# A change to a kernel

A Trainium2 kernel in Tile. Each change is traced through the code before it is run; then its result is given, and at the end why.

## The inputs

From the reference program:

~~~python
D_MODEL = 1024
BATCH = 1
SEQ = 256
DEPTH = 2
GRID_W = 64
CTX_LEN = 256
N_ADA = 9
FFN_DIM = 2816
RMS_EPS = 1e-6
ROPE_THETA = 10000.0
Q_BLOCK = 128
MLA_HEADS = 8
MLA_NOPE = 64
MLA_ROPE = 32
MLA_V = 64
MLA_Q_LORA = 256
MLA_KV_LORA = 128
MLA_SCALE = (MLA_NOPE + MLA_ROPE) ** -0.5
GLA_HEADS = 4
GLA_DK = 64
GLA_DV = 128
GLA_GATE_RANK = 16
GLA_GATE_TEMP = 16.0
GLA_CHUNK = 64
GQA_HEADS = 8
GQA_KV_HEADS = 2
GQA_HEAD_DIM = 64
GQA_SCALE = GQA_HEAD_DIM ** -0.5
HY_WIDTH = 512
HY_ORDER = 2
HY_SHORT = 3
HY_BANDS = 16
HY_EMB = 2 * HY_BANDS + 1
HY_HIDDEN = 64
HY_SIN_FREQ = 1.0
HY_DECAY_TARGET = 1e-2
HY_SHORT_DECAY_PCT = 0.3
HY_LONG_DECAY_PCT = 1.5
HY_FILTER_OUT_STD = 0.01
N_BRANCH = 4
BRANCH_WIDTH = 512
P_IN = sum(IN_SIZES)
kernel_name = "hybrid_parallel_mla_gla_gqa_hyena_dit_block"
~~~

The reference program's inputs, by name, type and shape:

~~~text
x: float32 [1, 256, 1024]
c: float32 [1, 1024]
ctx: float32 [1, 256, 1024]
c_ctx: float32 [1024]
ada_w: float32 [2, 1024, 9216]
ada_b: float32 [2, 9216]
norm_g: float32 [2, 3, 1024]
ffn_w_gate: float32 [2, 2, 1024, 2816]
ffn_w_up: float32 [2, 2, 1024, 2816]
ffn_w_down: float32 [2, 2, 2816, 1024]
w_in: float32 [2, 1024, 8384]
mla_q_norm_g: float32 [2, 256]
mla_w_uq: float32 [2, 256, 768]
mla_kv_norm_g: float32 [2, 128]
mla_w_ukv: float32 [2, 128, 1024]
gla_w_gate: float32 [2, 2, 16, 256]
gla_b_gate: float32 [2, 2, 256]
gla_norm_g: float32 [2, 128]
gqa_q_norm_g: float32 [2, 64]
gqa_k_norm_g: float32 [2, 64]
hy_sconv_w: float32 [2, 3, 1536]
hy_sconv_b: float32 [2, 1536]
hy_filt_w1: float32 [2, 33, 64]
hy_filt_b1: float32 [2, 64]
hy_filt_w2: float32 [2, 64, 64]
hy_filt_b2: float32 [2, 64]
hy_filt_w3: float32 [2, 64, 2048]
hy_filt_bias: float32 [2, 2, 512]
w_branch: float32 [2, 4, 512, 1024]
w_out: float32 [2, 1024, 1024]
final_g: float32 [1024]
~~~

## The kernel

This version passes the check below. Parts that the changes do not touch are left out, as marked.

~~~python
import math
from contextlib import ExitStack
import numpy as np
import concourse.bass as bass
import concourse.tile as tile
from concourse import mybir
F32 = mybir.dt.float32
F32R = mybir.dt.float32r
I32 = mybir.dt.int32
AF = mybir.ActivationFunctionType
ALU = mybir.AluOpType
AX = mybir.AxisListType
PSUM = bass.MemoryType.PSUM
P = 128
D = 1024
KD = 8
L = 256
NT = 512
DEPTH = 2
FFN = 2816
KF = FFN // P
EPS = 1e-6
PAIRS = ((0, 2), (1, 3), (4, 5), (6, 8), (7, 9), (10, 11), (12, 14), (13, 15), (16, 17))
GROUPS = ((0, 8), (8, 16), (16, 22))
VEC = {}
_o = 0
for _n, _w in (("norm_g", DEPTH * 3 * KD), ("ada_b", DEPTH * 72), ("final_g", KD), ("q_g", DEPTH * 2),
               ("kv_g", DEPTH), ("gla_b", DEPTH * 4), ("gla_g", DEPTH), ("sw", DEPTH * 36), ("sb", DEPTH * 12),
               ("hb", DEPTH * 2)):
    VEC[_n] = (_o, _w)
    _o += _w
NVEC = _o
TAB = {}
_o = 0
for _n, _w in (("kcos", 64), ("ksin", 64), ("spec", 2)):
    TAB[_n] = (_o, _w)
    _o += _w
NTAB = _o
SIZES = (256, 128, 32, 256, 256, 512, 32, 512, 512, 128, 128, 1536, 4096)
OFF = np.concatenate([[0], np.cumsum(SIZES)])
(O_CQ, O_CKV, O_KR, O_BQ, O_BK, O_BV, O_LR, O_OG, O_GQ, O_GK, O_GV, O_DP, O_GATE, _) = [int(v) for v in OFF]
AHEAD = 200
FIRST = 100
NF = 4
SHARE_W = 1
PHASES = {"first": {"fh": 11, "fl": 9, "hp": 8, "aw": 6, "ft": 5},
          "ffn": {"fh": 16, "fl": 10, "aw": 8},
          "mix": {"y": 8, "o": 16, "p": 11, "g": 10},
          "end": {"o": 12},
          "end1": {"mp": 9, "mg": 8, "qp": 9, "qg": 7},
          "end2": {"p": 11, "y": 4, "Yh": 4, "Yl": 4, "lv": 6, "lg": 4}}
SHARE = {"first": {"x": "v"},
         "ffn": {"x": "v"},
         "mix": {k: v for v, ks in (("v", "x hv mv lv"), ("p", "hp hH mp qp lp yh"), ("g", "hg mg qg lg yl"),
                                    ("y", "Yh Yl")) for k in ks.split()},
         "end": {"x": "v", "hv": "v", "mv": "v", "hg": "v", "hp": "p", "hH": "p", "yh": "p"}}
HEAD = 5
TM = ("ck", "vr", "cq", "gq0", "gq1", "bv0", "bv1", "og0", "og1")
MLA_SCALE = 96 ** -0.5
GQA_SCALE = 64 ** -0.5
def axial(dim):
    half = dim // 4
    freqs = (np.float32(10000.0) ** (-np.arange(half, dtype=np.float32) / np.float32(half))).astype(np.float32)
    t = np.arange(L)
    cs, sn = [], []
    for pos in (t // 64, t % 64):
        ang = pos.astype(np.float32)[:, None] * freqs[None, :]
        c, s = np.cos(ang).astype(np.float32), np.sin(ang).astype(np.float32)
        cs += [c, c]
        sn += [-s, s]
    return np.concatenate(cs, 1), np.concatenate(sn, 1)
def swap_cols(dim):
    half = dim // 4
    i = np.arange(dim)
    return np.where(i % (2 * half) < half, i + half, i - half)
def tables():
    T = {}
    tab = np.zeros((P, NTAB), np.float32)
    def put(n, a):
        o, w = TAB[n]
        tab[:, o:o + w] = a.reshape(P, w)
# ... lines 82 to 84 left out
    T["mtab"] = np.concatenate([np.tile(c.T, (4, 1)), np.tile(s.T, (4, 1))], 1)
    c, s = axial(64)
    T["gtab"] = np.stack([c, s]).reshape(2, 2, P, 64).transpose(2, 0, 1, 3).reshape(P, 256)
    sc = np.ones((P, NT), np.float32)
    sc[:64, 0::64] = 0.0
    sc[64:, 63::64] = 0.0
# ... lines 91 to 99 left out
    t = np.arange(L)
    ang = 2 * np.pi * ((t[:, None] * t[None, :]) % 512) / 512
    fre, fim = np.cos(ang), -np.sin(ang)
    ifim = fim.copy()
# ... lines 104 to 107 left out
    f = np.linspace(1e-4, 15, 16, dtype=np.float32)
    fw = w[:, None] * f[None, :]
    T["feat"] = np.concatenate([tl[:, None], np.cos(fw), -np.sin(fw)], -1).T
    dl = np.abs(np.linspace(math.log(1e-2) / 1.5, math.log(1e-2) / 0.3, 512, dtype=np.float32))
    wf = np.exp(-tl[:, None] * dl[None, :]).astype(np.float32)
    T["win"] = wf.reshape(2, P, 512)
    return T
def pack(inp):
    g = {k: np.asarray(v) for k, v in inp.items()}
    A = {}
    A["xT"] = np.concatenate([g["x"][0], g["ctx"][0]], 0).T.reshape(KD, P, NT)
    A["cc"] = np.stack([g["c"][0], g["c_ctx"]], -1).reshape(KD, P, 2).transpose(1, 0, 2)
    aw = g["ada_w"].reshape(DEPTH, KD, P, 18, 512)[:, :, :, np.array(PAIRS)]
    A["ada"] = aw.transpose(0, 3, 1, 2, 4, 5).reshape(DEPTH, 9, KD, P, 1024)
    gu = np.stack([g["ffn_w_gate"], g["ffn_w_up"]], 2)
    A["gu"] = (gu.reshape(DEPTH, 2, 2, KD, P, KF, P).transpose(0, 1, 5, 2, 4, 3, 6)
# ... lines 124 to 127 left out
    def put(n, a):
        o, w = VEC[n]
        v[:, o:o + w] = a.reshape(P, w)
# ... lines 131 to 155 left out
    def tiles(o, n, m=P):
        return (wi[..., o:o + n].reshape(DEPTH, KD, P, n // m, m).transpose(0, 3, 2, 1, 4)
                .reshape(DEPTH, n // m, P, KD * m))
# ... lines 159 to 182 left out
class Net:
    def __init__(self, ctx, tc, A, out):
        self.tc, self.nc, self.A, self.out = tc, tc.nc, A, out
        pool = lambda n, b, **k: ctx.enter_context(tc.tile_pool(name=n, bufs=b, **k))
# ... lines 187 to 202 left out
    def phase(self, name, sub=None):
        self.scopes[1].close()
        if sub is None:
            self.scopes[0].close()
            self.base = dict(self.fixed)
        self.pools = self.base if sub is None else dict(self.base)
        for k, b in PHASES[sub or name].items():
            self.pools[k] = self.scopes[sub is not None].enter_context(
                self.tc.tile_pool(name=f"{sub or name}_{k}", bufs=b, reuse_waits="tile"))
        self.lane = SHARE[name]
    def psa(self, i, name="acc"):
        return self.acc[i].tile([P, 512], F32, tag=f"acc{i}", name=name)
    def pss(self, name="S"):
        return self.sps.tile([P, 512], F32, tag="S", name=name)
    def pst(self, name="T"):
        return self.tps.tile([P, 512], F32, tag="T", name=name)
    def tl(self, kind, name, n=512, dt=F32):
        kind = self.lane.get(kind, kind)
        if kind not in self.pools:
            k = ("lr", "wlg", "scan", "mask", "F", "Bm", "STl", "STc").index(name)
            return self.up.tile([P, n], dt, tag=f"ul{k}", name=name)
        return self.pools[kind].tile([P, n], dt, tag=kind, name=name)
    def pair(self, kind, name, n=512, kind2=None):
        if n <= 256:
            x = self.tl(kind, name, 512, F32R)
            return x[:, :n], x[:, 256:256 + n]
        return self.tl(kind, name, n, F32R), self.tl(kind2 or kind, name, n, F32R)
    def packed(self, kind, name, n, count):
        q = 512 // n
        x = [self.tl(kind, name) for _ in range(count // q)]
        return [x[i // q][:, i % q * n:i % q * n + n] for i in range(count)]
    def t(self, name="t", dt=F32):
        return self.tl("t", name, 512, dt)
    def ld(self, tile, src):
        self.nc.sync.dma_start(out=tile, in_=src)
        return tile
    def first(self):
        return self.tc.high_priority(offset=AHEAD)
    def mm(self, out, l, r, start, stop):
        self.nc.tensor.matmul(out, l, r, start=start, stop=stop)
    def mm3(self, out, w, x, start, stop):
        self.mm(out, w[0], x[0], start, False)
        self.mm(out, w[0], x[1], False, False)
        self.mm(out, w[1], x[0], False, stop)
    def two(self, h, l, src, eng=None):
        self.nc.scalar.copy(h, src)
        (eng or self.nc.vector).tensor_sub(l, src, h)
    def two_scaled(self, h, l, src, sc):
        self.nc.scalar.activation(h, src, AF.Identity, scale=sc)
        self.nc.vector.scalar_tensor_tensor(out=l, in0=src, scalar=sc, in1=h, op0=ALU.mult, op1=ALU.subtract)
    def raw(self, ap, n, rows=P):
        r = self.wr.tile([P, 1024], F32, tag="wr", name="wr")
        self.nc.sync.dma_start(out=r[:rows, :n], in_=ap)
        return r
    def weights(self, ap, n, rows=P, piece=512):
        with self.tc.high_priority(offset=-self.ahead):
            return self.pieces(self.raw(ap, n, rows), n, rows, min(piece, n))
    def pieces(self, r, n, rows, piece):
        parts = []
        for o in range(0, n, piece):
            m = min(piece, n - o)
            h = self.wh.tile([P, 512], F32R, tag="wh", name="wh")
            l = self.wl.tile([P, 512], F32R, tag="wl", name="wl")
            self.piece += 1
            eng = self.nc.gpsimd if self.share and self.piece % self.share == 0 else None
            self.two(h[:rows, :m], l[:rows, :m], r[:rows, o:o + m], eng)
            parts.append((h, l))
        def at(c, m):
            h, l = parts[c // piece]
            c %= piece
            return h[:rows, c:c + m], l[:rows, c:c + m]
        return at
    def tr(self, out, src):
        p = src.shape[0]
        self.nc.tensor.transpose(out, src, self.ident[:p, :p])
    def tiny(self, name, n=16, dt=F32):
        return self.sm.tile([P, 16], dt, tag=name, name=name)[:, :n]
    def rsqrt(self, out, ss, n, scale):
        nc = self.nc
        v, vh, y, a = (self.tiny(x, n) for x in ("rs_v", "rs_vh", "rs_y", "rs_a"))
        i = self.tiny("rs_i", n, I32)
        nc.vector.tensor_scalar(out=v, in0=ss, scalar1=scale, scalar2=EPS, op0=ALU.mult, op1=ALU.add)
        nc.vector.tensor_single_scalar(i, v.bitcast(I32), 1, op=ALU.arith_shift_right)
        nc.vector.tensor_scalar(out=y.bitcast(I32), in0=i, scalar1=-1.0, scalar2=float(0x5f3759df),
                                op0=ALU.mult, op1=ALU.add)
        nc.vector.tensor_scalar_mul(vh, v, -0.5)
        for it in range(3):
            nc.vector.tensor_mul(a, y, y)
            nc.vector.tensor_mul(a, a, vh)
            nc.vector.scalar_tensor_tensor(out=out if it == 2 else y, in0=a, scalar=1.5, in1=y,
                                           op0=ALU.add, op1=ALU.mult)
    def load(self):
        nc, A, c = self.nc, self.A, self.const
        def ld(name, shape, src, dt=F32):
            t = c.tile(shape, dt, name=name)
            nc.sync.dma_start(out=t, in_=src)
            return t
        cc = ld("cc", [P, KD, 2], A["cc"])
        vec = ld("vec", [P, NVEC], A["vec"])
        self.v = {n: vec[:, o:o + w] for n, (o, w) in VEC.items()}
        self.ident = ld("ident", [P, P], A["ident"])
        tab = ld("tab", [P, NTAB], A["tab"])
        self.tab = {n: tab[:, o:o + w] for n, (o, w) in TAB.items()}
        self.ones = c.tile([P, 1], F32, name="ones")
        nc.vector.memset(self.ones, 1.0)
        cs = c.tile([P, KD, 32], F32, name="cs")
        nc.vector.memset(cs, 0.0)
        th = c.tile([P, KD, 2], F32, name="th")
        nc.scalar.activation(th, cc, AF.Tanh, scale=0.5)
        nc.vector.tensor_scalar(out=th, in0=th, scalar1=1.0, scalar2=0.5, op0=ALU.add, op1=ALU.mult)
        nc.vector.tensor_mul(cs[:, :, 0:2], th, cc)
        self.cs = cs
        self.xd = [self.dram.tile([KD, P, NT], F32, name=f"xd{l}") for l in range(DEPTH)]
        self.sp = {}
        self.hs = self.dram.tile([DEPTH, 2, 5, P, 512], F32, name="hs")
    def load_x(self, src, n=NT):
        self.x = []
        for k in range(KD):
            t = self.tl("x", "x")
            self.nc.sync.dma_start(out=t[:, :n], in_=src[k][:, :n])
            self.x.append(t)
    def ada(self, l, i):
        nc = self.nc
        if l not in self.mod:
            self.mod[l] = self.const.tile([P, 72, 2], F32, name=f"mod{l}")
        ps = self.pss("ada")
        n0, n1 = PAIRS[i]
        for k in range(KD):
            src = self.A["ada"][l, i, k]
            w = self.ld(self.tl("aw", "aw", 1024), src)
            w = [w[:, :512], w[:, 512:]]
            for e in range(2):
                r = 32 * (2 * (k % 2) + e)
                self.mm(ps[r:r + 32, :], self.cs[:, k, :], w[e], k < 2, k >= KD - 2)
        ev = self.t("adaev")
        nc.scalar.copy(ev, ps)
        T = self.pst("adaT")
        for q in range(4):
            self.tr(T[:, P * q:P * q + P], ev[:, P * q:P * q + P])
        T5 = T.rearrange("p (q e n z) -> p n q z e", q=4, e=2, n=2)
        w = 4 * (n1 - n0)
        dst = self.mod[l][:, 4 * n0:4 * n0 + 2 * w, :].rearrange("p (n q) s -> p n q s", n=2)
        bias = self.v["ada_b"][:, l * 72 + 4 * n0:l * 72 + 4 * n0 + 2 * w].rearrange("p (n q) -> p n q", n=2)
        r = self.sm.tile([P, 2, 4, 2], F32, tag="adar", name="adar")
        for e in range(2):
            nc.vector.tensor_reduce(out=r[:, e], in_=T5[:, e, :, 0:2, :], axis=AX.X, op=ALU.add)
            nc.vector.tensor_add(dst[:, e, :4, :], r[:, e], bias[:, e, :4].unsqueeze(2).to_broadcast([P, 4, 2]))
    def gain(self, l, i):
        t = self.sm.tile([P, KD, 2], F32, tag="G", name="G")
        g = self.v["norm_g"][:, (l * 3 + i) * KD:(l * 3 + i + 1) * KD]
        sc = self.mod[l][:, (3 * i + 1) * KD:(3 * i + 2) * KD, :]
        self.nc.vector.scalar_tensor_tensor(out=t, in0=sc, scalar=1.0, in1=g.unsqueeze(2).to_broadcast([P, KD, 2]),
                                            op0=ALU.add, op1=ALU.mult)
        return t, self.mod[l][:, 3 * i * KD:(3 * i + 1) * KD, :]
    def gate(self, l, i, f):
        t = self.sm.tile([P, KD, 2], F32, tag="gt", name="gt")
        self.nc.vector.tensor_scalar_mul(t, self.mod[l][:, (3 * i + 2) * KD:(3 * i + 3) * KD, :], f)
        return t
    def norm(self, G, sh, n, spill=None, split=False):
        nc = self.nc
        nt = n // P
        acc = self.t("nacc")
        st = self.pst("st")
        for k in range(KD):
            if spill is not None:
                nc.sync.dma_start(out=spill[k][:, :n], in_=self.x[k][:, :n])
            if k == 0:
                nc.scalar.activation(acc[:, :n], self.x[k][:, :n], AF.Square)
                continue
            sq = self.t("sq")
            nc.scalar.activation(sq[:, :n], self.x[k][:, :n], AF.Square)
            if k < KD - 1:
                nc.gpsimd.tensor_add(acc[:, :n], acc[:, :n], sq[:, :n])
        for src, last in ((acc, False), (sq, True)):
            for t in range(nt):
                self.mm(st[:, t:t + 1], src[:, t * P:t * P + P], self.ones, not last and t == 0, last and t == nt - 1)
        rs = self.tiny("rs", nt)
        self.rsqrt(rs, st[:, :nt], nt, 1.0 / D)
        B = self.pst("B")
        for t in range(nt):
            self.tr(B[:, t * P:t * P + P], rs[:, t:t + 1].to_broadcast([P, P]))
        if sh is None:
            for k in range(KD):
                o = self.t("fo")
                nc.vector.scalar_tensor_tensor(out=o[:, :n], in0=self.x[k][:, :n], scalar=G[:, k:k + 1],
                                               in1=B[:, :n], op0=ALU.mult, op1=ALU.mult)
                nc.sync.dma_start(out=self.out[k], in_=o[:, :n])
            return None
        u = []
        for k in range(KD):
            tmp = self.t("utmp")
            a = self.up.tile([P, 512], F32R, tag=f"uh{k}", name="uh")
            b = self.up.tile([P, 512], F32R, tag=f"ul{k}", name="ul")
            for s in range(n // L):
                c = slice(s * L, s * L + L)
                h, lo = ((a, b)[s][:, :L], (a, b)[s][:, L:]) if split else (a[:, c], b[:, c])
                nc.vector.scalar_tensor_tensor(out=tmp[:, c], in0=self.x[k][:, c], scalar=G[:, k, s:s + 1],
                                               in1=B[:, c], op0=ALU.mult, op1=ALU.mult)
                nc.scalar.activation(h, tmp[:, c], AF.Identity, bias=sh[:, k, s:s + 1], scale=1.0)
                nc.vector.scalar_tensor_tensor(out=lo, in0=tmp[:, c], scalar=sh[:, k, s:s + 1],
                                               in1=h, op0=ALU.add, op1=ALU.subtract)
            u.append((a, b))
        if not split:
            return lambda k, c0, c1: (u[k][0][:, c0:c1], u[k][1][:, c0:c1])
        def at(k, c0, c1):
            x, o = u[k][c0 // L], c0 // L * L
            return x[:, c0 - o:c1 - o], x[:, L + c0 - o:L + c1 - o]
        at.step = L
        return at
    def fm(self, p, w, u, n, m=P):
        q = min(n, getattr(u, "step", n))
        for c in range(0, n, q):
            for k in range(KD):
                self.mm3(p[:m, c:c + q], w(k * m, m), u(k, c, c + q), k == 0, k == KD - 1)
    def tm(self, ap, u, toks):
        ps = [self.psa(0, "tm") for _ in toks[::2]]
        for c in range(2):
            w = self.weights(ap[c], 1024)
            for t in toks:
                for j in range(4):
                    k = 4 * c + j
                    out = ps[t // 2][:, t % 2 * 256:t % 2 * 256 + 256]
                    self.mm3(out, u(k, t * P, t * P + P), w(j * 256, 256),
                             k == 0 and t % 2 == 0, k == KD - 1 and t % 2 == 1)
            if c == 0:
                yield
        return ps
    def ffn(self, l, f, u, n, gt, filler=()):
        nc, A = self.nc, self.A
        filler = list(filler)
        for g0, g1 in GROUPS:
            hs = []
            for j in range(g0, g1):
                ps = []
                for e in range(2):
                    w = self.weights(A["gu"][l, f, j, e], 1024)
                    p = self.psa(e, "gu")
                    self.fm(p, w, u, n)
                    ps.append(p)
                t = self.t("ft")
                nc.scalar.activation(t[:, :n], ps[0][:, :n], AF.Tanh, scale=0.5)
                nc.vector.scalar_tensor_tensor(out=t[:, :n], in0=t[:, :n], scalar=1.0, in1=ps[0][:, :n],
                                               op0=ALU.add, op1=ALU.mult)
                nc.vector.tensor_mul(t[:, :n], t[:, :n], ps[1][:, :n])
                h, lo = self.pair("fh", "hh", n, "fl")
                self.two(h[:, :n], lo[:, :n], t[:, :n])
                hs.append((h, lo))
                for _ in range(2 if j < 8 else 1):
                    if filler:
                        filler.pop(0)()
            if gt.__class__ is tuple:
                gt = self.gate(*gt)
            q = g1 - g0
            for m in range(KD):
                w = self.weights(A["dn"][l, f, m, :, g0 * P:g1 * P], q * P)
                p = self.psa(m % 2, "dn")
                for j in range(q):
                    self.mm3(p[:, :n], w(j * P, P), (hs[j][0][:, :n], hs[j][1][:, :n]),
                             j == 0, j == q - 1)
                self.resid(p, m, n, gt)
    def resid(self, p, m, n, gt):
        for s in range(n // L):
            c = slice(s * L, s * L + L)
            self.nc.vector.scalar_tensor_tensor(out=self.x[m][:, c], in0=p[:, c], scalar=gt[:, m, s:s + 1],
                                                in1=self.x[m][:, c], op0=ALU.mult, op1=ALU.add)
    def spill(self, l, key, i, n=512):
        t = self.tl("m", key)
        return t, lambda: self.nc.sync.dma_start(out=self.sp[l, key][i][:, :n], in_=t[:, :n])
    def prep(self, l, u, nq):
        nc, A = self.nc, self.A
        n = nq * P
        copies = (nc.scalar.copy, nc.vector.tensor_copy)
        for key in TM + ("bq", "bk"):
            self.sp[l, key] = self.dram.tile([2, P, 512], F32, name=f"sp_{key}{l}")
        for i, key in enumerate(TM):
            toks = range(nq if key in ("cq", "gq0", "gq1", "og0", "og1") else 4)
            if key == "og0":
                for kk, m, sc in (("bk", NT, 1.0), ("bq", n, 0.125)):
                    for c in range(2):
                        p = self.psa(0, kk)
                        self.fm(p, self.weights(A["w_" + kk][l, c], 1024), u, m)
                        x, put = self.spill(l, kk, c, m)
                        nc.scalar.activation(x[:, :m], p[:, :m], AF.Copy, scale=sc)
                        put()
                        yield
            ps = yield from self.tm(A["w_tm"][l, i], u, toks)
            for b, p in enumerate(ps):
                x, put = self.spill(l, key, b)
                if key in ("og0", "og1"):
                    nc.scalar.activation(x, p, AF.Tanh, scale=0.5)
                    nc.vector.scalar_tensor_tensor(out=x, in0=x, scalar=1.0, in1=p, op0=ALU.add, op1=ALU.mult)
                else:
                    copies[b % 2](x, p)
                put()
            yield
    def softmax(self, S, nk, scale):
        nc = self.nc
        mx, nb, rs, ri = (self.tiny(x, 1) for x in ("sx_m", "sx_b", "sx_s", "sx_r"))
        nc.vector.reduce_max(out=mx, in_=S[:, :nk], axis=AX.X)
        nc.vector.tensor_scalar_mul(nb, mx, -scale)
        p = self.t("P")
        nc.scalar.activation(p[:, :nk], S[:, :nk], AF.Exp, bias=nb, scale=scale, accum_out=rs)
        nc.vector.reciprocal(ri, rs)
        nc.vector.tensor_scalar_mul(p[:, :nk], p[:, :nk], ri)
        return p
    def attend(self, kind, heads, score, v, scale, s, dst):
# ... lines 509 to 512 left out
        for j in range(2):
            pt = [self.tl(kind, "pt") for _ in range(nkt // 2)]
            for i in range(2):
                S = self.pss("S")
                score(j, 2 * s + i, S[:, :nkt * P], slice(k0 * P, NT))
                p = self.softmax(S, nkt * P, scale)
                T = self.pst("PT")
                for kt in range(nkt):
# ... lines 521 to 526 left out
        O = self.pst("O")
# ... lines 528 to 546 left out
    def mla(self, l, nq, out):
        nc, A = self.nc, self.A
# ... lines 549 to 554 left out
        qtab = self.ld(self.tl("mp", "qtab"), A["mtab"])
        ss = self.tiny("m_ss", 8)
        if nq < 4:
            nc.vector.memset(ss, 1.0)
        for t in range(4):
            j = self.t("junk")
            if t < nq:
                nc.scalar.activation(j[:, :256], cqs[t], AF.Square, scale=1.0 / 16, accum_out=ss[:, t:t + 1])
            nc.scalar.activation(j[:, 256:384], cks[t], AF.Square, scale=1.0 / 16, accum_out=ss[:, 4 + t:5 + t])
        nc.vector.tensor_scalar_mul(ss[:, 4:8], ss[:, 4:8], 2.0)
        rs = self.tiny("m_rs", 8)
        self.rsqrt(rs, ss, 8, 1.0)
        krp = self.tl("mg", "krp")
        for t in range(4):
            if t < nq:
                nc.vector.tensor_scalar_mul(cqs[t], cqs[t], rs[:, t:t + 1])
            nc.scalar.activation(cks[t], cks[t], AF.Copy, scale=rs[:, 4 + t:5 + t])
            kr, o = part("vr", t, 128, 32), krp[:, 96 * t + 64:96 * t + 96]
            nc.gpsimd.memset(krp[:, 96 * t:96 * t + 64], 0.0)
            if t < 2:
                b = self.sm.tile([P, 64], F32, tag="krb", name="krb")
# ... lines 576 to 584 left out
        for k in (2, 3, 0, 1):
            T = self.pst("aT")
            w = n if k < 2 else NT
            for t in range(w // P):
                c = slice(t * P, t * P + P)
# ... lines 590 to 599 left out
            else:
                self.two(kb[0][0][64:96], kb[0][1][64:96], T[64:96])
                for i in (1, 2):
                    for e in range(2):
                        nc.gpsimd.tensor_copy(kb[i][e][64:96], kb[0][e][64:96])
        yield
        w = self.weights(A["w_uv"][l], 512)
# ... lines 607 to 630 left out
        for hp in range(4):
# ... lines 632 to 635 left out
            for j in range(2):
# ... lines 637 to 645 left out
                r = rot[h // 4][32 * (h % 4):32 * (h % 4) + 32]
                nc.gpsimd.tensor_copy(qh[64:96, :L], r[:, :L])
                nc.gpsimd.tensor_copy(ql[64:96, :L], r[:, L:])
                qs.append((qh, ql))
            yield
            def score(j, t, S, keys):
                c = slice(t * P, t * P + P)
                self.mm3(S, (qs[j][0][:96, c], qs[j][1][:96, c]), (ks[j][0][:96, keys], ks[j][1][:96, keys]), True, True)
# ... lines 654 to 659 left out
    def gqa(self, l, nq, out):
        nc, A = self.nc, self.A
# ... lines 662 to 672 left out
        def rope(o, src, e, t, heads):
            w = heads * 64
            o3, s3 = (x.rearrange("p (h d) -> p h d", h=heads) for x in (o, src))
            if t >= 2:
                nc.vector.tensor_mul(o3, s3, gv[:, 128 * e:128 * e + 64].unsqueeze(1).to_broadcast([P, heads, 64]))
                return
            b = self.t("rpb")
            nc.vector.tensor_mul(o3, s3, gt[:, e, 0, t].unsqueeze(1).to_broadcast([P, heads, 64]))
            self.swapmul(b[:, :w], src, gt[:, e, 1, t], heads, 16)
            nc.gpsimd.tensor_add(o, o, b[:, :w])
        def normed(x, heads):
            w = heads * 64
            sq = self.t("gsq")
            nc.scalar.activation(sq[:, :w], x, AF.Square)
            ss, rs = self.tiny("g_ss", heads), self.tiny("g_rs", heads)
            nc.vector.tensor_reduce(out=ss, in_=sq[:, :w].rearrange("p (h d) -> p h d", h=heads), axis=AX.X, op=ALU.add)
            self.rsqrt(rs, ss, heads, 1.0 / 64)
            x3 = x.rearrange("p (h d) -> p h d", h=heads)
            nc.vector.tensor_mul(x3, x3, rs.unsqueeze(2).to_broadcast([P, heads, 64]))
            return x
        gval = [self.ld(self.tl("qp", "gval"), self.sp[l, "vr"][b]) for b in range(2)]
        kr = self.tl("qg", "kr")
        for b in range(2):
            k = self.ld(self.tl("qg", "gk"), self.sp[l, "ck"][b])
            x = self.t("gkn")[:, :256]
            nc.gpsimd.tensor_copy(x.rearrange("p (t d) -> p t d", t=2),
                                  k.rearrange("p (t d) -> p t d", t=2)[:, :, :P])
            normed(x, 4)
# ... lines 701 to 703 left out
        T = self.pst("kT")
# ... lines 705 to 723 left out
        for hp in range(4):
            T = self.pst("qT")
# ... lines 726 to 733 left out
            def score(j, t, S, keys):
                c = slice(t * P, t * P + P)
                self.mm(S, qs[j][:, c], ks[kv][0][:, keys], True, False)
                self.mm(S, qs[j][:, c], ks[kv][1][:, keys], False, True)
            dst = self.pair("o", "oc", n)
# ... lines 739 to 744 left out
    def gla(self, l, nq, out):
        nc, A = self.nc, self.A
# ... lines 747 to 749 left out
        T = pst("lrT")
# ... lines 751 to 763 left out
        FB = [self.tl("lp", "F"), self.tl("lp", "Bm")]
# ... lines 765 to 769 left out
        for h in range(4):
# ... lines 771 to 781 left out
            nc.scalar.activation(a, a, AF.Exp, scale=-1.0)
            nc.scalar.activation(a, a, AF.Ln, bias=1.0)
            nc.vector.tensor_scalar(out=la, in0=pre, scalar1=b, scalar2=0.0, op0=ALU.add, op1=ALU.min)
            nc.vector.tensor_sub(la, la, a)
            bc, dk = a, la
            nc.vector.tensor_tensor_scan(out=bc[:64], data0=sc[:64], data1=la[:64], initial=0.0,
                                         op0=ALU.mult, op1=ALU.add)
            nc.vector.tensor_tensor_scan(out=bc[64:, ::-1], data0=sc[64:, ::-1], data1=la[64:, ::-1], initial=0.0,
                                         op0=ALU.mult, op1=ALU.add)
            b3 = bc.rearrange("p (c t) -> p c t", t=64)
            e1 = self.t("e1")
            eL = self.tiny("eL", 8)
            for e, last in ((0, 63), (1, 0)):
                q = slice(64 * e, 64 * e + 64)
                bl = b3[q, :, last:last + 1]
                nc.vector.tensor_sub(dk[q].rearrange("p (c t) -> p c t", t=64), b3[q], bl.to_broadcast([64, 8, 64]))
                nc.scalar.activation(eL[q], b3[q, :, last], AF.Exp, scale=1.0 / 16)
            nc.scalar.activation(dk, dk, AF.Exp, scale=-1.0 / 16)
            nc.scalar.activation(e1[:, :n], bc[:, :n], AF.Exp, scale=1.0 / 16)
            ki = bc
            nc.scalar.activation(ki[:, :n], bc[:, :n], AF.Exp, scale=-1.0 / 16)
            nc.vector.tensor_mul(qd[:, :n], qd[:, :n], e1[:, :n])
            nc.vector.tensor_mul(ki[:, :n], kd[:, :n], ki[:, :n])
            nc.vector.tensor_mul(kd, kd, dk)
            yield
            for e in range(2):
                X = pss("AT")
# ... lines 809 to 815 left out
            AT = self.tl("lg", "ATs")
            nc.gpsimd.tensor_add(AT[:, :n], FB[0][:, :n], FB[1][:, :n])
            T = pst("keT")
            for t in range(4):
# ... lines 820 to 822 left out
            U = [pss("U0"), pst("U1")]
# ... lines 824 to 827 left out
            ST = [self.tl("lp", "STl"), self.tl("lp", "STc")]
            state = lambda c: ST[c // 4][:, (c % 4) * P:(c % 4) * P + P]
            for q, order in ((slice(0, 64), (4, 5, 6, 7, 0, 1, 2, 3)), (slice(64, 128), (7, 6, 5, 4, 3, 2, 1, 0))):
                if nq == 4:
                    nc.vector.memset(state(order[0])[q], 0.0)
                for i in range(7):
# ... lines 834 to 837 left out
                    else:
                        nc.vector.scalar_tensor_tensor(out=state(d)[q], in0=state(c)[q], scalar=eL[q, c:c + 1], in1=up,
                                                       op0=ALU.mult, op1=ALU.add)
            yield
            O = pst("Og")
            for t in range(nq):
                c = slice(t * P, t * P + P)
                self.mm(O[:, c], AT[:, c], v(t, h), True, False)
                for e in range(2):
                    ch = 2 * t + e
                    self.mm(O[64 * e:64 * e + 64, c], qd[:, ch * 64:ch * 64 + 64], state(ch), False, True)
            z = self.t("z")
            z3 = z[:, :n].rearrange("p (t d) -> p t d", d=P)
            nc.scalar.activation(z[:, :n], O[:, :n], AF.Square)
            ss, rs = self.tiny("l_ss", nq), self.tiny("l_rs", nq)
            nc.vector.tensor_reduce(out=ss, in_=z3, axis=AX.X, op=ALU.add)
            self.rsqrt(rs, ss, nq, 1.0 / P)
            for t in range(nq):
                c = slice(t * P, t * P + P)
                nc.vector.scalar_tensor_tensor(out=z[:, c], in0=O[:, c], scalar=rs[:, t:t + 1],
                                               in1=sg(t, h), op0=ALU.mult, op1=ALU.mult)
            T = pst("obT")
            for t in range(nq):
# ... lines 861 to 865 left out
    def dft(self, n):
        f = []
        for i in range(n):
            r = self.raw(self.A["dft"][i], 512)
            h, l = self.tl("hp", "dfth", 512, F32R), self.tl("hp", "dftl", 512, F32R)
            self.two(h, l, r[:, :512])
            f.append((h, l))
        return f
    def ft(self, name):
        return self.tl("ft", name) if self.early else self.t(name)
    def fps(self, i, name):
        return self.psa(i, name) if self.early else (self.pss, self.pst)[i](name)
    def sin(self, out, ps, b):
        nc = self.nc
        a, k = self.ft("sa"), self.ft("sk")
        A, K = a[:64, :L], k[:64, :L]
        nc.vector.tensor_scalar(out=A, in0=ps, scalar1=b, scalar2=None, op0=ALU.add)
        nc.vector.tensor_scalar(out=K, in0=A, scalar1=float(0.5 / math.pi), scalar2=12582912.0, op0=ALU.mult, op1=ALU.add)
        nc.vector.tensor_scalar(out=K, in0=K, scalar1=-12582912.0, scalar2=None, op0=ALU.add)
        for c in (6.28125, 0.0019350051879882812, 3.0199159819567e-07):
            nc.vector.scalar_tensor_tensor(out=A, in0=K, scalar=-c, in1=A, op0=ALU.mult, op1=ALU.add)
        nc.vector.tensor_scalar(out=A, in0=A, scalar1=3.1415925, scalar2=-3.1415925, op0=ALU.min, op1=ALU.max)
        nc.scalar.activation(out, A, AF.Sin)
    def filters(self):
        nc, A = self.nc, self.A
        F = self.dft(2)
# ... lines 892 to 895 left out
        for l in range(DEPTH):
# ... lines 897 to 908 left out
            for od in range(2):
# ... lines 910 to 913 left out
                for t in range(2):
# ... lines 915 to 924 left out
                    d = self.ft("hdif")
                    nc.gpsimd.tensor_sub(d, f[0], f[1])
                    nc.gpsimd.tensor_add(f[0], f[0], f[1])
                    r = []
                    for x in (f[0], d):
# ... lines 930 to 935 left out
                for m in range(2):
                    for e in range(2):
# ... lines 938 to 941 left out
                        x = self.ft("spx")
                        nc.scalar.activation(x, p, AF.Copy, scale=sp[:, m:m + 1])
                        if m == 0 and e == 1:
                            nc.gpsimd.memset(x[0:1], 0.0)
                        nc.sync.dma_start(out=self.hs[l, od, 2 * m + e], in_=x)
                        if m == 0 and e == 0:
# ... lines 948 to 956 left out
    def hyena(self, l, u, nseq, out):
        nc, A = self.nc, self.A
        n = nseq * L
        def conv(i, z):
            p = self.psa(1, "dp")
            self.fm(p, self.weights(A["w_dp"][l, i], 1024), u, n)
            w = [self.v["sw"][:, l * 36 + j * 12 + i:l * 36 + j * 12 + i + 1] for j in range(3)]
            nc.scalar.activation(z[:, :n], p[:, :n], AF.Identity, scale=w[1],
                                 bias=self.v["sb"][:, l * 12 + i:l * 12 + i + 1])
            z3, p3 = (x[:, :n].rearrange("p (s t) -> p s t", t=L) for x in (z, p))
            nc.vector.scalar_tensor_tensor(out=z3[:, :, 1:], in0=p3[:, :, :L - 1], scalar=w[0], in1=z3[:, :, 1:],
                                           op0=ALU.mult, op1=ALU.add)
            nc.vector.scalar_tensor_tensor(out=z3[:, :, :L - 1], in0=p3[:, :, 1:], scalar=w[2], in1=z3[:, :, :L - 1],
                                           op0=ALU.mult, op1=ALU.add)
        src = self.packed("hv", "hv", n, 4)
        for i in range(4):
            conv(8 + i, src[i])
            yield
        F = self.dft(3)
        for od in range(2):
            zt = []
            for t in range(2 * nseq):
                T = self.pst("zT")
                for c in range(4):
                    self.tr(T[:, c * P:c * P + P], src[c][:, t * P:t * P + P])
                h, lo = self.tl("o", "zth", 512, F32R), self.tl("o", "ztl", 512, F32R)
                self.two(h, lo, T)
                zt.append((h, lo))
            yield
            H = [self.ld(self.tl("hH", "H"), self.hs[l, od, i]) for i in range(5)]
# ... lines 987 to 995 left out
            for s in range(nseq):
                Y = []
                for m in range(2):
# ... lines 999 to 1009 left out
                    nc.vector.tensor_mul(d, pz[1], H[4] if m == 0 else H[2])
                    nc.gpsimd.tensor_sub(a, a, b)
                    nc.gpsimd.tensor_add(c, c, d)
                    for x in (a, c):
                        Y.append(self.pair("Yh", "Y", 512, "Yl"))
# ... lines 1015 to 1032 left out
        out.extend(dst)
    def merge(self, l, b, ob, u, n, first=False, last=None):
        nc, A = self.nc, self.A
        if first:
            self.y = self.packed("y", "y", n, KD)
        for mp in range(4):
            wb = self.weights(A["w_br"][l, b, mp], 1024)
            for e in range(2):
# ... lines 1041 to 1043 left out
                t = self.tl("m", "mt")
                if n == NT:
                    nc.scalar.activation(t[:, :n], pg[:, :n], AF.Tanh, scale=0.5)
                    p = self.psa(1, "br")
                else:
                    p = pg[:, n:]
                for k in range(4):
                    self.mm3(p[:, :n], wb(e * 512 + k * P, P), (ob[k][0][:, :n], ob[k][1][:, :n]), k == 0, k == 3)
                if n < NT:
                    nc.scalar.activation(t[:, :n], pg[:, :n], AF.Tanh, scale=0.5)
                y = self.y[m]
                nc.vector.scalar_tensor_tensor(out=y if first else t[:, :n], in0=t[:, :n], scalar=1.0, in1=p[:, :n],
                                               op0=ALU.add, op1=ALU.mult)
                if not first:
                    nc.vector.tensor_add(y, y, t[:, :n])
                if last is not None:
                    h, lo = self.pair("yh", "yh", n, "yl")
                    self.two(h[:, :n], lo[:, :n], y)
                    last.append((h, lo))
                yield
    def weave(self, chains, fill):
        chains = list(chains)
        more = True
        while chains or more:
            for c in list(chains):
                with self.first():
                    self.ahead = AHEAD
                    if next(c, 0) is not None:
                        chains.remove(c)
                    self.ahead = 0
            more = next(fill, 0) is None
    def mixer(self, l, u, last):
        nseq = 1 if last else 2
        self.phase("end" if last else "mix")
        nq, n = 2 * nseq, nseq * L
        oa, ob, oc, od, y = [], [], [], [], []
        if last:
            self.phase("end", "end1")
            self.share = SHARE_W
            prep = self.prep(l, u, nq)
            for _ in range(2 * HEAD):
                next(prep)
            self.weave([self.mla(l, nq, oa), self.gqa(l, nq, oc)], prep)
            self.phase("end", "end2")
            def merges():
                yield from self.merge(l, 0, oa, u, n, first=True)
                yield from self.merge(l, 2, oc, u, n)
            self.weave([self.hyena(l, u, nseq, od), self.gla(l, nq, ob)], merges())
            for _ in self.merge(l, 3, od, u, n):
                pass
            self.share = 0
        else:
            self.weave([self.hyena(l, u, nseq, od)], self.prep(l, u, nq))
            self.weave([self.mla(l, nq, oa)], self.merge(l, 3, od, u, n, first=True))
            self.weave([self.gqa(l, nq, oc)], self.merge(l, 0, oa, u, n))
            self.weave([self.gla(l, nq, ob)], self.merge(l, 2, oc, u, n))
        for _ in self.merge(l, 1, ob, u, n, last=y):
            pass
        self.load_x(self.xd[l], n)
        gt = self.gate(l, 1, 0.5)
        for m in range(KD):
            w = self.weights(self.A["w_out"][l, m], 1024)
            p = self.psa(m % 2, "wo")
            self.fm(p, w, lambda k, c0, c1: (y[k][0][:, c0:c1], y[k][1][:, c0:c1]), n)
            self.resid(p, m, n, gt)
    def run(self):
        self.load()
        self.phase("first")
        f = self.filters()
        self.early = True
        next(f)
        with self.tc.high_priority(offset=FIRST):
            self.ada(0, 0)
            self.load_x(self.A["xT"])
            self.ada(0, 1)
            u = self.norm(*self.gain(0, 0), NT)
        for _ in range(NF):
            next(f, 0)
        self.early = False
        for l in range(DEPTH):
            last = l == DEPTH - 1
            n = L if last else NT
            self.ada(l, 2)
            later = lambda l, *p: [(lambda i=i: self.ada(l, i)) for i in p]
            fill = []
            if l == 0:
                fill = [lambda: next(f, 0)] * (11 - NF)
            self.ffn(l, 0, u, NT, (l, 0, 0.25), fill + later(l, 3, 4, 6, 7))
            u = self.norm(*self.gain(l, 1), NT, self.xd[l], last)
            self.ada(l, 5)
            self.mixer(l, u, last)
            self.phase("ffn")
            u = self.norm(*self.gain(l, 2), n)
            self.ada(l, 8)
            self.ffn(l, 1, u, n, (l, 2, 0.25), [] if last else later(l + 1, 0, 1))
            if not last:
                u = self.norm(*self.gain(l + 1, 0), NT)
        self.norm(self.v["final_g"], None, L)
def emit(tc, A, out):
    with ExitStack() as ctx:
        Net(ctx, tc, A, out).run()
def kernel(**inputs):
    import concourse.bacc as bacc
    from concourse.bass_utils import run_bass_kernel_spmd
    arrays = pack(inputs)
    nc = bacc.Bacc("TRN2", target_bir_lowering=False, num_devices=1)
    A = {n: nc.dram_tensor(f"in_{n}", a.shape, mybir.dt.from_np(a.dtype), kind="ExternalInput").ap()
         for n, a in arrays.items()}
    out = nc.dram_tensor("out_y", (KD, P, L), F32, kind="ExternalOutput").ap()
    with tile.TileContext(nc, ) as tc:
        emit(tc, A, out)
    r = run_bass_kernel_spmd(nc, [{f"in_{n}": a for n, a in arrays.items()}], core_ids=[0])
    y = r.results[0]["out_y"]
    return np.ascontiguousarray(y.reshape(D, L).T)[None]
~~~

## The check

Each version is built for the chip and then run in the instruction-level simulator with its race detector on. The run must end, and the outputs must be finite and agree with the reference within bounds. A version can fail by a data race, a semaphore race, a deadlock, NaN or inf, wrong values, a read of memory that it has not written, or a refusal by the build. The simulator fills memory that was never written with NaN and refuses most reads of bytes that still belong to an earlier tile. Tile gives a tile its slot at its first write; tiles of one tag take their slots in the order in which the code first writes them, while other ready work may be reordered; a deadlock over slots is found when the kernel is built.

## Change 1, to the kernel above

~~~diff
--- before.py
+++ after.py
@@ -40,8 +40,7 @@
 OFF = np.concatenate([[0], np.cumsum(SIZES)])
 (O_CQ, O_CKV, O_KR, O_BQ, O_BK, O_BV, O_LR, O_OG, O_GQ, O_GK, O_GV, O_DP, O_GATE, _) = [int(v) for v in OFF]
 AHEAD = 200
-FIRST = 100
-NF = 4
+NF = 0
 SHARE_W = 1
 PHASES = {"first": {"fh": 11, "fl": 9, "hp": 8, "aw": 6, "ft": 5},
           "ffn": {"fh": 16, "fl": 10, "aw": 8},
@@ -279,18 +278,19 @@
         return self.sm.tile([P, 16], dt, tag=name, name=name)[:, :n]
     def rsqrt(self, out, ss, n, scale):
         nc = self.nc
-        v, vh, y, a = (self.tiny(x, n) for x in ("rs_v", "rs_vh", "rs_y", "rs_a"))
-        i = self.tiny("rs_i", n, I32)
+        v, y, a, z = (self.tiny(x, n) for x in ("rs_v", "rs_y", "rs_a", "rs_z"))
+        c = 0.703952253
         nc.vector.tensor_scalar(out=v, in0=ss, scalar1=scale, scalar2=EPS, op0=ALU.mult, op1=ALU.add)
-        nc.vector.tensor_single_scalar(i, v.bitcast(I32), 1, op=ALU.arith_shift_right)
-        nc.vector.tensor_scalar(out=y.bitcast(I32), in0=i, scalar1=-1.0, scalar2=float(0x5f3759df),
+        nc.vector.tensor_scalar(out=y.bitcast(I32), in0=v.bitcast(I32), scalar1=-0.5, scalar2=float(0x5f1ffff9),
                                 op0=ALU.mult, op1=ALU.add)
-        nc.vector.tensor_scalar_mul(vh, v, -0.5)
-        for it in range(3):
-            nc.vector.tensor_mul(a, y, y)
-            nc.vector.tensor_mul(a, a, vh)
-            nc.vector.scalar_tensor_tensor(out=out if it == 2 else y, in0=a, scalar=1.5, in1=y,
-                                           op0=ALU.add, op1=ALU.mult)
+        nc.vector.tensor_mul(a, y, y)
+        nc.vector.tensor_mul(a, a, v)
+        nc.vector.scalar_tensor_tensor(out=y, in0=a, scalar=-2.38924456, in1=y, op0=ALU.add, op1=ALU.mult)
+        nc.vector.tensor_mul(a, y, y)
+        nc.vector.tensor_scalar_mul(z, y, -0.375 * c)
+        nc.vector.scalar_tensor_tensor(out=a, in0=a, scalar=c * c, in1=v, op0=ALU.mult, op1=ALU.mult)
+        nc.vector.scalar_tensor_tensor(out=a, in0=a, scalar=-10.0 / 3.0, in1=a, op0=ALU.add, op1=ALU.mult)
+        nc.vector.scalar_tensor_tensor(out=out, in0=a, scalar=5.0, in1=z, op0=ALU.add, op1=ALU.mult)
     def load(self):
         nc, A, c = self.nc, self.A, self.const
         def ld(name, shape, src, dt=F32):
@@ -358,7 +358,7 @@
         t = self.sm.tile([P, KD, 2], F32, tag="gt", name="gt")
         self.nc.vector.tensor_scalar_mul(t, self.mod[l][:, (3 * i + 2) * KD:(3 * i + 3) * KD, :], f)
         return t
-    def norm(self, G, sh, n, spill=None, split=False):
+    def stats(self, n, spill=None):
         nc = self.nc
         nt = n // P
         acc = self.t("nacc")
@@ -381,6 +381,10 @@
         B = self.pst("B")
         for t in range(nt):
             self.tr(B[:, t * P:t * P + P], rs[:, t:t + 1].to_broadcast([P, P]))
+        return B
+    def norm(self, G, sh, n, spill=None, split=False, B=None):
+        nc = self.nc
+        B = B or self.stats(n, spill)
         if sh is None:
             for k in range(KD):
                 o = self.t("fo")
@@ -390,17 +394,20 @@
             return None
         u = []
         for k in range(KD):
-            tmp = self.t("utmp")
+            xb, y = self.t("xb"), self.t("uy")
+            nc.vector.tensor_mul(xb[:, :n], self.x[k][:, :n], B[:, :n])
             a = self.up.tile([P, 512], F32R, tag=f"uh{k}", name="uh")
             b = self.up.tile([P, 512], F32R, tag=f"ul{k}", name="ul")
             for s in range(n // L):
                 c = slice(s * L, s * L + L)
                 h, lo = ((a, b)[s][:, :L], (a, b)[s][:, L:]) if split else (a[:, c], b[:, c])
-                nc.vector.scalar_tensor_tensor(out=tmp[:, c], in0=self.x[k][:, c], scalar=G[:, k, s:s + 1],
-                                               in1=B[:, c], op0=ALU.mult, op1=ALU.mult)
-                nc.scalar.activation(h, tmp[:, c], AF.Identity, bias=sh[:, k, s:s + 1], scale=1.0)
-                nc.vector.scalar_tensor_tensor(out=lo, in0=tmp[:, c], scalar=sh[:, k, s:s + 1],
-                                               in1=h, op0=ALU.add, op1=ALU.subtract)
+                nc.scalar.activation(h, xb[:, c], AF.Identity, bias=sh[:, k, s:s + 1], scale=G[:, k, s:s + 1])
+                nc.gpsimd.tensor_scalar(out=y[:, c], in0=xb[:, c], scalar1=G[:, k, s:s + 1],
+                                        scalar2=sh[:, k, s:s + 1], op0=ALU.mult, op1=ALU.add)
+                if split:
+                    nc.vector.tensor_sub(lo, y[:, c], h)
+            if not split:
+                nc.vector.tensor_sub(b[:, :n], y[:, :n], a[:, :n])
             u.append((a, b))
         if not split:
             return lambda k, c0, c1: (u[k][0][:, c0:c1], u[k][1][:, c0:c1])
@@ -1112,11 +1119,11 @@
         f = self.filters()
         self.early = True
         next(f)
-        with self.tc.high_priority(offset=FIRST):
-            self.ada(0, 0)
-            self.load_x(self.A["xT"])
-            self.ada(0, 1)
-            u = self.norm(*self.gain(0, 0), NT)
+        self.load_x(self.A["xT"])
+        self.ada(0, 0)
+        B = self.stats(NT)
+        self.ada(0, 1)
+        u = self.norm(*self.gain(0, 0), NT, B=B)
         for _ in range(NF):
             next(f, 0)
         self.early = False
~~~

### Trace

1. The hunks, in order.
   - Constants: `FIRST` is removed and `NF` goes from 4 to 0.
   - `rsqrt`: tags `rs_vh` and `rs_i` go and `rs_z` comes. There is a new seed constant and two refinement steps in place of three.
   - `norm` is cut into `stats(n, spill)`, which returns the PSUM tile `B` (tag T), and `norm(..., B=None)`.
   - The per-k body of `norm`: `utmp` becomes `xb` and `uy`, both of tag t. A GpSimd `tensor_scalar` is added, and the subtract covers `[:, :n]` when not split.
   - `run`: the priority block goes. The order is `load_x`, `ada(0,0)`, `stats`, `ada(0,1)`, `norm`.

2. Names. `FIRST` was read only in `with self.tc.high_priority(offset=FIRST)`, which is removed. `NF` is read in `range(NF)` and `[...] * (11 - NF)`, now 0 and 11. The generator still receives one `next` early and 11 later, as 1 + 4 + 7 before.

3. Do the 11 filter steps all run before `hs` is read? `ffn` pops two fillers per j for j < 8 and one per j after. The list holds 11 + 4 = 15 entries; j = 0 takes entries 0 and 1, j = 5 takes the eleventh, j = 7 takes the last. `hyena` reads `self.hs` only in `mixer`, after this `ffn`. The adas 3, 4, 6, 7 also finish there, and `ada(l, 2)` precedes `ffn`, so `gate(l, 0)` after group 0 finds its columns.

4. Steps 2 to 5 of the generator now run with `self.early` False, so `ft` gives tag t and `fps` gives S or T in place of `ft` and acc. Could they hold too many t slots? Part of `filters` is left out. The loop `for l in range(DEPTH)` repeats one body. With five early steps of twelve, most of that body already ran in the non-early mode inside `ffn`. The printed lines show no new kind of holding.

5. `rsqrt` arithmetic. The seed is bits = `0x5f1ffff9` - bits(v)/2. The VectorE computes in fp32, so bit patterns near 1e9 round to multiples of 64. That is a relative disturbance of about 1e-5 in the seed, which the later steps absorb. The result is a positive int32.
   - With r0 = v·y², the line `scalar=-2.38924456, in1=y, op0=ALU.add` gives y' = -(2.38924456 - r0)·y. The true estimate is y1 = -c·y', with c = 0.703952253.
   - At an ideal seed r0 = 1 this gives y1/y = 0.7040 · 1.3892 = 0.978. Is that too poor? These constants are a minimax pair whose seed sits off 1. For v = 1: bits 0x3f800000, half is 0x1fc00000, and the seed is 0x3f5ffff9, about 0.875. Then r0 = 0.7656 and y1 = 0.70395 · 1.62362 · 0.875 = 1.0001. The error is 1e-4.
   - For v = 2: half of 0x40000000 is 0x20000000, and the seed is 0x3f1ffff9 = 0.625. r0 = 0.78125 and y1 = 0.70395 · 1.60799 · 0.625 = 0.70747, against 0.70711. The error is 5e-4.
   - For v = 1.5: half is 0x1fe00000 and the seed is 0x3f3ffff9 = 0.75. r0 = 0.84375 and y1 = 0.70395 · 1.54549 · 0.75 = 0.81596, against 0.81650. The error is -6.6e-4.

6. The second step. `a` = y'²; then `scalar=c * c, in1=v` gives r = v·y1². Next is (r - 10/3)·r, and the last line is (r² - 10r/3 + 5)·z, with z = -0.375·c·y' = 0.375·y1. At r = 1 the bracket is 8/3, times 0.375 is 1. This is y1·(15 - 10r + 3r²)/8, whose error is cubic: about 2.5·(6.6e-4)³, below 1e-9. The sign is right because z takes the minus. `y` is read by both `a` and `z` before anything replaces it, and `out` is only written last.

7. Operands of `rsqrt`. `v` may read `st` from PSUM as its only tensor input. The rest are SBUF tiles of at most 16 columns. `out=a, in0=a, in1=a` is in place at identical addresses, the same elementwise order. `rs_z` replaces two tags of equal size, so space shrinks.

8. `stats` before `ada(0,1)`. `self.x` is written by `load_x` just before, so the Square reads loaded data. `rs` is consumed by the transposes. Does holding `B` jam tag T? First writes of T are: adaT(0,0), st, B, adaT(0,1). `B` is released only after all eight `xb` products. The `xb` slots drain through lines needing `G` and `sh`, hence `mod`. PAIRS[0] = (0, 2) writes columns 0–3 and 8–11, and PAIRS[1] = (1, 3) writes 4–7 and 12–15, so `ada(0,1)` really is needed.

9. Continuing: adaT(0,1) needs a second T slot while `B` lives. `st` is released by the first op of `rsqrt`, which does not depend on `ada(0,1)`. With two T banks the chain moves; with one it could lock up. The pool depths lie in the left-out part of `__init__`. PSUM has 8 banks over acc0, acc1, S and T, and `tm` needs two of acc0, which leaves room for a depth of two on T but does not prove it. This stays a residual risk.

10. Tag t in that stretch: adaev, nacc, sq ×7, adaev, then xb and uy per k. Each sq is freed by the GpSimd add or by the final matmul. adaev(0,1) waits only on those. xb and uy need two slots per k, and the ops reading xb wait on nothing later. No cycle appears.

11. `B = B or self.stats(n, spill)`: for other calls `B` is None, so `stats` runs with spill passed through. For the passed tile, truth testing is ordinary Python unless the object defines otherwise; nothing printed shows that. `norm(final_g, None, L)` gets `stats(256)` and reads `B[:, :256]`, both halves written by t = 0, 1.

12. The new body. `xb` = x·B reads one PSUM input and one SBUF input on VectorE. The GpSimd op reads `xb`, `G` (pool sm) and `sh` (const), all SBUF, and writes `uy` in SBUF. No PSUM operand reaches GpSimd, so the rule in the Trainium skill (PSUM — Partial Sum Buffer) holds. ScalarE takes pointer scale and bias, as `conv` does.

13. Values: h = rounded(G·xb + sh), y = G·xb + sh in fp32, lo = y - h, so h + lo equals y closely. Any fused-rounding difference in h is absorbed by lo.
    - Not split, n = 512: s = 0 and 1 fill `y` and `a` columns 0–255 and 256–511; then `tensor_sub(b[:, :n], ...)` covers both. n = 256: one trip, 256 columns.
    - Split, n = 512: s = 0 writes `a` left with h and right with lo; s = 1 does the same in `b`. `at` reads `x[:, L + c0 - o:...]` for lo. It matches.

14. Ordering. Every new cross-engine edge (DVE to ACT, DVE to Pool, Pool to DVE) is a tile access that Tile semaphores. The removed priority block carried no waits. `mod[0]` is written in full for `gain(0, 0)` before it is read.

15. Weighing: the arithmetic checks out at three sample values, and fill counts, spans and operands close. The riskiest new access is `B` in tag T held over `adaT` of `ada(0,1)`; `st` being freed by `in0=ss` in `rsqrt` closes it for two slots. The forecast is that the version passes, with a slot deadlock as the main alternative.

Verdict before the run: it passes the check (chance of passing: 84 in 100).

### Result

The version passed the check.

## Why change 1 passed

A near version produced NaN or inf:

~~~text
NonfiniteError: hs_114 has 65536 nan elements, 100%
~~~

From that version to this one:

~~~diff
--- before.py
+++ after.py
@@ -41,5 +41,5 @@
 (O_CQ, O_CKV, O_KR, O_BQ, O_BK, O_BV, O_LR, O_OG, O_GQ, O_GK, O_GV, O_DP, O_GATE, _) = [int(v) for v in OFF]
 AHEAD = 200
-NF = 4
+NF = 0
 SHARE_W = 1
 PHASES = {"first": {"fh": 11, "fl": 9, "hp": 8, "aw": 6, "ft": 5},
@@ -1135,5 +1135,4 @@
             fill = []
             if l == 0:
-                f = self.filters()
                 fill = [lambda: next(f, 0)] * (11 - NF)
             self.ffn(l, 0, u, NT, (l, 0, 0.25), fill + later(l, 3, 4, 6, 7))
~~~

The place most easily broken is the count of steps of `filters`, which writes `self.hs`. One generator is made in `run` by `f = self.filters()`. It gets one `next(f)`, no steps from `range(NF)` with `NF = 0`, and 11 from `[lambda: next(f, 0)] * (11 - NF)`: 12 in all, as 1 + 4 + 7 in the kernel before. `ffn` pops the eleventh at j = 5, before `hyena` loads `self.hs[l, od, i]`.

The near version had `NF = 4` and made a second generator just before `fill`. That one starts again from the beginning and gets 11 - 4 = 7 steps; the five steps of the first are repeated, not continued. Its last steps never run, so slabs of `hs` stay unwritten. The message fits: 65536 = 128 · 512 elements, one `[P, 512]` slab, all NaN; that `hs_114` is such a slab is likely. The rule comes from the code (a new generator keeps no progress) and from the check's statement that unwritten memory is NaN.

The restructured `norm` holds because `ada(0, 0)` and `ada(0, 1)` together write columns 0 to 15 before `gain(0, 0)` reads them. The new `rsqrt` ends within about 1e-9 relative by its arithmetic, before fp32 rounding, at the values recounted.

On a chip. No chip run of this version is shown, and a pass in the simulator leaves that open.

The trace in hindsight. The forecast was right. Steps 2 and 3 decided it: one generator, 1 + 11 steps, the eleventh filler at j = 5. One number is slightly off. Step 5 says "The error is -6.6e-4" for v = 1.5; 1.0879544 · 0.75 = 0.815966 against 0.816497 gives -6.5e-4, which changes nothing. Steps 4 and 9 rested on left-out lines, the body of `filters` and the pool depths. The pass settles both doubts for this build: no slot deadlock over tag T and none over tag t. It also shows that the truth test of `B or self.stats(n, spill)` does not stop the build.

To carry over. When a change moves or re-counts the `next` calls of a generator that writes a buffer, count the steps each generator object receives before the buffer's first read, and check that no line makes a second object in between.
